# A change to a kernel

A Trainium2 kernel in raw Bass. Each change is traced through the code before it is run; then its result is given, and at the end why.

## The inputs

From the reference program:

~~~python
D_MODEL = 1024
BATCH = 1
SEQ = 256
DEPTH = 2
MEM_LEN = 256
EPS = 1e-6
Q_BLOCK = 128
A_HEADS = 8
A_QK_DIM = 64
A_V_DIM = 2 * A_QK_DIM
A_WIDTH = A_HEADS * A_V_DIM
B_WIDTH = D_MODEL // 2
CONV_W = 3
C_HEADS = 12
C_DIM = 128
C_WIDTH = C_HEADS * C_DIM
X_HEADS = 4
X_DIM = 128
X_WIDTH = X_HEADS * X_DIM
EVEN_MIX = A_WIDTH + B_WIDTH + X_WIDTH
ODD_MIX = C_WIDTH + X_WIDTH
EVEN_IN = 4 * A_WIDTH + 4 * B_WIDTH + 2 * X_WIDTH
ODD_IN = 4 * C_WIDTH + C_HEADS + 2 * X_WIDTH
N_EVEN = (DEPTH + 1) // 2
N_ODD = DEPTH // 2
HG_HEADS = 4
HG_DK = 128
HG_DV = 128
HG_WIDTH = HG_HEADS * HG_DK
HG_CHUNK = 32
CV_CH = D_MODEL - HG_HEADS * HG_DV
CV_K = 31
IN_COLS = 4 * HG_WIDTH + 2 * CV_CH
POOL_WINDOWS = (2, 4, 8, 16)
POOL_GROUPS = len(POOL_WINDOWS)
POOL_CH = D_MODEL // POOL_GROUPS
XA_HEADS = 4
XA_DH = D_MODEL // XA_HEADS
D_FF = -(-(8 * D_MODEL) // (3 * 256)) * 256
ALPHA = (2 * DEPTH) ** 0.25
BETA = (8 * DEPTH) ** -0.25
LN_EPS = 1e-5
RMS_EPS = 1e-6
def setup_inputs(seed=0):
    out = dict(first_inputs(seed))
    for name, value in second_inputs(seed + 1).items():
        if name != "x":
            out[name + "_2"] = value
    return out
def setup_inputs(seed=0):
    import zlib
    import numpy as np
    out = dict(_drawn_inputs(seed))
    spreads = {}
    factors = {'e_norm_g': 3.073,
     'e_a_q_norm_g': 8.0,
     'e_a_k_norm_g': 8.0,
     'e_a_out_norm_g': 7.713,
     'e_b_conv_b': 8.0,
     'e_x_q_norm_g': 8.0,
     'e_x_k_norm_g': 8.0,
     'e_mem_norm_g': 8.0,
     'o_norm_g': 8.0,
     'o_c_q_norm_g': 8.0,
     'o_c_k_norm_g': 8.0,
     'o_x_q_norm_g': 8.0,
     'o_x_k_norm_g': 8.0,
     'o_mem_norm_g': 8.0,
     'lb_param_2': 6.399,
     'mem_ln_g_2': 8.0,
     'mem_ln_b_2': 5.507,
     'hg_norm_g_2': 8.0,
     'cv_b_2': 64.0,
     'cv_ln_g_2': 200.0,
     'cv_ln_b_2': 200.0,
     'pool_scale_2': 8.0}
    for name, (base, spread) in spreads.items():
        noise = np.random.default_rng([zlib.crc32(name.encode()), seed]).standard_normal(out[name].shape)
        drawn = base * np.exp(spread * noise) if base else spread * noise
        out[name] = __import__('jax').numpy.asarray(drawn.astype(out[name].dtype))
    for name, factor in factors.items():
        out[name] = (out[name] * factor).astype(out[name].dtype)
    return out
~~~

## The kernel

This version passes the check below. Parts that the changes do not touch are left out, as marked.

~~~python
from contextlib import ExitStack
import numpy as np
import concourse.bass as bass
from concourse import mybir
F32 = mybir.dt.float32
F32R = mybir.dt.float32r
ALU = mybir.AluOpType
ACT = mybir.ActivationFunctionType
AX = mybir.AxisListType
P = 128
SEQ = 256
D = 1024
# ... lines 13 to 34 left out
UNIT0, BANK0 = {}, {}
_u = _k = 0
for _name, _kind, _n in PHASES:
    UNIT0[_name], BANK0[_name] = _u, _k
# ... lines 39 to 57 left out
HEADS = ([("A", h) for h in range(A_HEADS)] + [("X", h) for h in range(X_HEADS)]
# ... lines 59 to 71 left out
    phase, before, count, out_name = BESIDE[name]
# ... lines 73 to 83 left out
    if kind == "A":
        return BANK0["e_beside"] + 2 * (hd // 4) + 2
    return BANK0["o_nat"] + (16, 22, 26)[hd // 4]
def z_unit(kind, hd):
    if kind == "A":
        return BANK0["e_nat"] + 14
    if kind == "X":
        return BANK0["e_nat"] + 15 if hd < 2 else BANK0["e_beside"] + 13
    return BANK0["o_nat"] + (13 + hd // 2 if kind == "Y" else (17, 18, 23, 24, 27, 28)[hd // 2])
# ... lines 93 to 99 stand in the diff
    GCOL[_n] = _c
    _c += _r
for _n, _r in G2_ROWS:
    GCOL[_n] = _c
    _c += _r
G2_N = _c - 16
GCOL["cv_w"] = _c
G3_N = CV_K * 4
G_N = _c + G3_N
POWS = [("mem", 2), ("x", 2), ("mk_e", 8), ("aq", 32), ("ak", 32), ("xq_e", 8), ("h1", 2), ("mk_o", 8),
        ("cq", 24), ("xq_o", 8), ("ck_0", 16), ("ck_1", 8), ("mem2_0", 1), ("mem2_1", 1), ("hg", 8)]
# ... lines 111 to 113 left out
POW_AT, POW_N = {}, {}
_c = 0
for _i, (_n, _w) in enumerate(POWS):
    POW_AT[_n] = (_c, _w)
    POW_N[_n] = _i + 1
    _c += _w
POW_W = _c
TURNS = [("mem", 4), ("x", 4), ("h1", 4), ("h2", 4), ("mem2", 4), ("mix0", 4), ("xa0", 4), ("mix1", 4), ("xa1", 4)]
# ... lines 122 to 126 left out
def turned(name, groups=None):
    return TURN_AT[name] + (dict(TURNS)[name] if groups is None else groups)
# ... lines 129 to 147 left out
def build_program(nc, t, out):
    with ExitStack() as ctx:
        def sb(name, words, dt=F32):
            return ctx.enter_context(nc.sbuf_tensor(name, [P, words], dt))
        def sem(name):
            return ctx.enter_context(nc.semaphore(name))
# ... lines 154 to 160 left out
        nat = sb("nat", 14 * D)
        mkv = sb("mkv", 4 * D)
        att = sb("att", 4992)
        cst = sb("cst", C_N)
        gT = sb("gT", G_N)
        bc = sb("bc", 1)
        qs = sb("qs", 5)
        pow_in, pow_out = sb("pow_in", POW_W), sb("pow_out", POW_W)
# ... lines 169 to 173 left out
        bank = [ctx.enter_context(nc.psum_tensor(f"bank{i}", [P, 512], F32)) for i in range(8)]
# ... lines 175 to 189 left out
        def tv(ap):
            return ap.rearrange("p (k n) -> p k n", n=SEQ)
        hv = two(h[:, :], D)
        uh, ul, yh_, yl_ = tv(u_hi), tv(u_lo), tv(y_hi[:, :]), tv(y_lo[:, :])
        nrm = two(att[:, 0:2 * D], D)
        memA = tv(mkv[:, 2 * D:4 * D])
        MKT = tv(mkv[:, 0:D])
        MV = two(mkv[:, D:2 * D], 512)
        KT2 = tv(mkv[:, 0:2 * D])
        V2 = two(mkv[:, 2 * D:4 * D], D)
        def region(at, w):
            return two(nat[:, at:at + 2 * w], w)
        eQ, eK, eV, eZ = (region(2048 * i, D) for i in range(4))
        eXQ, eXZ = region(8192, 512), tv(nat[:, 9216:10240])
        eBH, eBC, eBB, eBZ = (tv(nat[:, 10240 + 1024 * i:11264 + 1024 * i]) for i in range(4))
        MKN = region(6144, 512)
        oQ, oK, oV = (region(3072 * i, 1536) for i in range(3))
        oZ = tv(nat[:, 9216:12288])
        oXQ, oXZ = region(12288, 512), tv(nat[:, 13312:14336])
        HA, HG, HQ, SF, SN = (tv(nat[:, 1024 * i:1024 * i + 1024]) for i in range(5))
        HV, GG = region(5120, 512), region(6144, 512)
        LF, HB, KT = (tv(nat[:, 7168 + 1024 * i:8192 + 1024 * i]) for i in range(3))
        KN, STM = region(0, 512), region(1024, 512)
        ON, SQ = region(3072, 512), region(4096, 512)
        STATE = nat[:, 10240:14336].rearrange("p (n w) -> p n w", w=512)
# ... lines 215 to 221 stand in the diff
        PSC = nat[:, 4096:5120]
        SG, HF = nat[:, 6144:7168], nat[:, 7168:8192]
        PM = nat[:, 8192:9728].rearrange("p (g n) -> p g n", n=384)
        PW = tv(nat[:, 9728:11776])
        PT_ = tv(att[:, 2 * D:4 * D])
        KT1 = tv(nat[:, 11776:13824])
        MLG, MLB = nat[:, 12288:13312], nat[:, 13312:14336]
        qk = [att[:, 512 * i:512 * i + 512] for i in range(2)]
        Sb = [att[:, 1024 + 768 * i:1792 + 768 * i] for i in range(2)]
        pT = [att[:, 2560 + 512 * i:3072 + 512 * i] for i in range(2)]
        ys = [att[:, 3584 + 512 * i:4096 + 512 * i] for i in range(2)]
        tp = att[:, 4608:4992]
        rows = nat[:, 13312:13696]
        msq = nat[:, 7168:8192]
# ... lines 236 to 246 left out
        cfl, cft = att[:, 3584:3840], att[:, 3840:4096]
        cfs, cfo = att[:, 4096:4352], att[:, 4352:4608]
# ... lines 249 to 252 left out
        lbs = small[:, 144:148]
        decay = small[:, 148:180]
        epsc = small[:, 180:181]
        w_landed = [sem("w_landed0"), sem("w_landed1")]
        hi_done, lo_done = sem("hi_done"), sem("lo_done")
        half_done, row0_done = sem("half_done"), sem("row0_done")
        bank_out = sem("bank_out")
        evacuated = sem("evacuated")
        x_in, cst_in, mem2_in = [sem("x_in0"), sem("x_in1")], sem("cst_in"), sem("mem2_in")
# ... lines 262 to 268 stand in the diff
        dve_step, act_step, pool_step = sem("dve_step"), sem("act_step"), sem("pool_step")
        gains_t, gains_ready = sem("gains_t"), sem("gains_ready")
        lam_sum, lam_exp = sem("lam_sum"), sem("lam_exp")
        nrm_ready = sem("nrm_ready")
        tT, tV, tL = sem("tT"), sem("tV"), sem("tL")
        memG_v, memG_ready = sem("memG_v"), sem("memG_ready")
        memA_in, ln_done, mem_ln_in = sem("memA_in"), sem("ln_done"), sem("mem_ln_in")
        mkn_ready, mk_t, mk_ready = sem("mkn_ready"), sem("mk_t"), sem("mk_ready")
        conv_ready, conv_hi, conv_lo = sem("conv_ready"), sem("conv_hi"), sem("conv_lo")
        qk_ready = sem("qk_ready")
        gate_ready = sem("gate_ready")
        h_ready = sem("h_ready")
        cf_split, cf_mm, cf_act, cf_dve, cum_mm, cum_ready = (
            sem(n) for n in ("cf_split", "cf_mm", "cf_act", "cf_dve", "cum_mm", "cum_ready"))
# ... lines 283 to 291 stand in the diff
        lb_exp, lb_sub = sem("lb_exp"), sem("lb_sub")
        h_split = sem("h_split")
        gate_part, gate_on, up_part, up_sum = (sem(n) for n in ("gate_part", "gate_on", "up_part", "up_sum"))
        pm_mm, pm_ev, pm_out, pw_scaled = sem("pm_mm"), sem("pm_ev"), sem("pm_out"), sem("pw_scaled")
        stored = sem("stored")
        block = ctx.enter_context(nc.Block())
        @block.sync
        def _(sp):
# ... lines 300 to 370 left out
            def row(r0, c, src, width=P):
                sp.dma_start(rows[r0:r0 + src.shape[0], c:c + width], src).then_inc(rows2_in, 16)
            row(0, P, t["e_b_conv_w"][0].rearrange("w (k p) -> (w k) p", p=P))
            row(12, P, t["e_b_conv_b"][0].rearrange("(k p) -> k p", p=P))
            for i, name in enumerate(("cv_b_2", "cv_ln_g_2", "cv_ln_b_2")):
                row(16 + 4 * i, P, t[name][0].rearrange("(k p) -> k p", p=P))
            row(28, P, t["lb_param_2"].rearrange("w (k p) -> (w k) p", p=P))
            for i, name in enumerate(("e_a_q_norm_g", "e_a_k_norm_g")):
                row(40 + i, P, t[name], 64)
                row(40 + i, P + 64, t[name], 64)
            for i, name in enumerate(("e_x_q_norm_g", "e_x_k_norm_g", "o_c_q_norm_g", "o_c_k_norm_g",
                                      "o_x_q_norm_g", "o_x_k_norm_g")):
                row(42 + i, P, t[name])
# ... lines 384 to 389 stand in the diff
            load(1, False, 4, t["e_w_mem_kv"][0][512:1024, 512:1024].rearrange("(k p) n -> p k n", p=P))
            w = t["e_w_in"][0]
            u = pairs(4, w, 0, 8)
            u = pairs(u, w, 6144, 2)
            u = pairs(u, w, 3072, 4)
            u = k8(u, w, 6656, 1)
            u = pairs(u, w, 2048, 4)
            u = k8(u, w, 4096, 8)
# ... lines 398 to 414 left out
            u = UNIT0["ab_t"]
# ... lines 416 to 440 left out
        def _(pe):
# ... lines 442 to 446 left out
            def k8_unit(slot, bk, xh, xl, wait_lo, wait_bank, fresh=None, between=None):
                for half in range(2):
                    if fresh is not None:
                        pe.wait_ge(tL, fresh[half])
# ... lines 451 to 453 left out
                    if half == 0 and wait_bank is not None:
                        pe.wait_ge(evacuated, wait_bank)
# ... lines 456 to 462 left out
            def row_unit(slot, part, banks, xh, xl, wait_lo, wait_bank, fresh=None, between=None):
                for half in range(2):
                    if fresh is not None:
                        pe.wait_ge(tL, fresh[half])
# ... lines 467 to 469 left out
                    for m in range(2):
                        if part == 0 and half == 0 and wait_bank is not None:
                            pe.wait_ge(evacuated, wait_bank + m)
# ... lines 473 to 508 left out
            def down_unit(slot, kt, wait_lo, first, last, banks=DOWN, wait_bank=None, between=None):
# ... lines 510 to 523 left out
                for half in range(2):
# ... lines 525 to 527 left out
                    for m in range(2):
                        xs = slice(P * m, P * m + P)
                        for n in range(2):
                            at = 2048 * slot + 1024 * half + 512 * n
                            if wait_bank is not None and half == 0 and m == 1 and n == 1:
                                pe.wait_ge(evacuated, wait_bank)
# ... lines 534 to 543 left out
            def turn_pairs(src, count, banks=(6, 7)):
                for _ in range(count):
                    n = turn_n[0]
                    turn_n[0] += 1
                    if n >= 4:
                        pe.wait_ge(tL, n - 1)
# ... lines 550 to 555 left out
            def turn_tile(src, m):
                for kh in range(2):
                    n = turn_n[0]
                    turn_n[0] += 1
                    pe.wait_ge(tL, n - 3)
# ... lines 561 to 580 left out
            def turn_mk(n):
                pe.wait_ge(mkn_ready, n)
                pe.wait_ge(tL, turn_n[0])
# ... lines 584 to 588 left out
            def st_turn_qk(g):
# ... lines 590 to 592 left out
                if hd == 0:
                    pe.wait_ge(qk_ready, {"A": 1, "X": 2, "Y": 3, "C": 4}[kind])
# ... lines 595 to 608 left out
            def st_scores(g):
# ... lines 610 to 613 left out
                if kind == "G":
                    pe.wait_ge(evacuated, BANK0["xq0" if g < 32 else "xq1"] + hd + 1)
                if kind in "XY" and hd == 0:
                    pe.wait_ge(mk_ready, 1 if kind == "X" else 2)
# ... lines 618 to 631 left out
                elif kind == "C":
                    b = bank[SC[pr]]
                    row = pick[0:12, hd:hd + 1].to_broadcast([12, P])
# ... lines 635 to 664 left out
            def st_values(g):
# ... lines 666 to 682 left out
                if kind in "AC" and hd % 2 == 0:
                    pe.wait_ge(evacuated, v_unit(kind, hd))
# ... lines 685 to 704 left out
            def attention(name):
                lo, hi = PASS[name]
                for s in range(lo, hi + LAG):
# ... lines 708 to 719 left out
                    elif kind == "DN":
                        if j == 0:
                            pe.wait_ge(evacuated, BANK0[phase] + before + count)
# ... lines 723 to 751 left out
            def ffn(name, layer):
# ... lines 753 to 762 left out
                def gate_up(off, lo_w, ev_w, up_w, fresh=None):
                    for half in range(2):
                        if fresh is not None:
                            pe.wait_ge(tL, fresh[half])
                        pe.wait_ge(lo_done, lo_w + half)
                        if half == 0:
                            pe.wait_ge(evacuated, ev_w)
# ... lines 770 to 787 left out
                def gate_up_tiles(lo_w, ev_w, up_w, fresh, between):
                    slots = (base % 2, (base + 1) % 2)
                    banks = ((0, 1), (6, 7))
                    pe.wait_ge(tL, fresh[0])
                    pe.wait_ge(evacuated, ev_w)
# ... lines 793 to 799 left out
                    pe.wait_ge(tL, fresh[1])
# ... lines 801 to 859 left out
                down_unit(u % 2, 2 * ((FFN_STEPS - 1) % 2), 2 * u + 1, False, True)
            pe.wait_ge(id_in, 16)
            pe.wait_ge(mrow_in, 16)
            pe.transpose(bank[5][:, 0:8], rows[0:8, 0:P], ident[0:8, 0:8]).then_inc(gains_t, 1)
            for m in range(2):
                pe.wait_ge(mem_in[m], 16)
            turn_pairs(nrm, 4, (6, 7, 2, 3))
            pe.wait_ge(rows_in, 16)
# ... lines 868 to 874 stand in the diff
            row_of("e_kv", 2, yh_, yl_)
            pe.wait_ge(nrm_ready, 2)
            pe.wait_ge(memA_in, 4)
            turn_pairs(nrm, 2)
            row_of("e_kv", 3, yh_, yl_, between=lambda: turn_pairs(nrm, 2))
            row_phase("e_nat", uh, ul, 4, fresh=tuple(turned("x", n + 1) for n in range(4)))
            turn_mk(1)
            row_phase("e_nat", uh, ul, 10, 4)
# ... lines 883 to 892 left out
            row_phase("o_kv", yh_, yl_, 2, 2)
            row_phase("o_nat", uh, ul, 6, fresh=tuple(turned("h1", n + 1) for n in range(4)))
# ... lines 895 to 898 left out
            for k in range(8):
                cs = slice(12 * k, 12 * k + 12)
# ... lines 901 to 927 left out
            def key_turn():
                pe.wait_ge(hg_k, 1)
# ... lines 930 to 932 left out
                mm.then_inc(hg_tr, 1)
            def chunk_scores():
# ... lines 935 to 938 left out
                mm.then_inc(hg_st, 1)
            def state_part(n):
                if n == 0:
                    pe.wait_ge(hg_kn, 1)
                    pe.wait_ge(evacuated, BANK0["ab_nat"] + 2)
                if n >= 2:
                    pe.wait_ge(hg_s, n - 1)
# ... lines 946 to 949 left out
                mm.then_inc(hg_ds, 1)
            def chunk_out(m):
                pe.wait_ge(hg_sm, 2)
# ... lines 953 to 955 left out
                for j in range(4):
# ... lines 957 to 959 left out
                    pe.wait_ge(hg_s, n)
# ... lines 961 to 964 left out
                mm.then_inc(hg_o, 1)
            def out_turn():
                pe.wait_ge(hg_y, 1)
# ... lines 968 to 971 left out
                mm.then_inc(hg_yt, 1)
# ... lines 973 to 992 left out
            pe.wait_ge(tL, turned("mem2"))
# ... lines 994 to 1001 left out
            pe.wait_ge(hg_sm, 2)
# ... lines 1003 to 1053 left out
        def _(act):
            steps = [0]
            def mark(ins):
                ins.then_inc(act_step, 1)
                steps[0] += 1
            def hi(slot, half, landed, free):
# ... lines 1060 to 1064 left out
                act.activation(w_hi[:, at:at + 1024], w_raw[:, at:at + 1024], ACT.Copy).then_inc(hi_done, 1)
            def step(u, evac, kappa, i=None, between=None, after=None, b=None):
                v = u + 2
                i_land, i_half = (16 * i, 4 * i) if i is not None else (0, 0)
                live = i is not None or v < UNITS
                if live:
                    hi(v % 2, 0, i_land + 16 * (v // 2 + 1), i_half + (2 * u + 1))
                if between is not None:
                    between()
                act.wait_ge(half_done, i_half + (2 * u + 2))
                if evac is not None:
                    evac(kappa % 2 if b is None else b)
                if after is not None:
                    after()
                if live:
                    hi(v % 2, 1, i_land + 16 * (v // 2 + 1), i_half + (2 * u + 2))
# ... lines 1081 to 1087 left out
            def copy_out(dst, col, func=ACT.Copy):
                def go(b):
                    act.activation(dst(col), two(bank[b][:, :], SEQ), func).then_inc(evacuated, 1)
                return go
# ... lines 1092 to 1106 left out
            def row_out(dst, col, func=ACT.Copy):
                def go(m, b):
                    to = dst[:, m, 512 * col:512 * col + 512] if isinstance(col, int) else dst[:, m, bass.ds(512 * col, 512)]
                    act.activation(to, bank[b][:, :], func).then_inc(evacuated, 1)
                return go
            def scaled_out(dst):
                at = POW_AT["mem"][0]
                def go(m, b):
                    act.activation(dst[:, m, :], bank[b][:, :], ACT.Copy, scale=pow_out[:, at + m:at + m + 1])\
                        .then_inc(evacuated, 1)
# ... lines 1117 to 1151 left out
            def t_dst(r):
                return lambda c: r[:, bass.ds(2 * c, 2), :] if not isinstance(c, int) else r[:, 2 * c:2 * c + 2, :]
            hi_n = [0]
            def turned_hi(dh, g, count, banks=(6, 7)):
                for _ in range(count):
# ... lines 1157 to 1159 left out
                    for j in range(2):
                        k = 2 * (n % 4) + j
                        ins = act.activation(dh[:, k, :], bank[banks[n % len(banks)]][:, SEQ * j:SEQ * j + SEQ], ACT.Copy,
                                             scale=gT[:, g + k:g + k + 1])
                    ins.then_inc(tV, 1)
            def tile_hi(dh, m, k0=0):
                for kh in range(2):
# ... lines 1167 to 1169 left out
                    act.activation(dh[:, k0 + 4 * kh:k0 + 4 * kh + 4, P * m:P * m + P], two(bank[TURN_BANKS[n % 4]][:, :], P),
                                   ACT.Copy).then_inc(tV, 1)
# ... lines 1172 to 1181 left out
            def mem_gain(k, col):
                act.activation(yh_[:, k, :], memA[:, k, :], ACT.Copy, scale=gT[:, col + k:col + k + 1]).then_inc(memG_v, 1)
            def mk_gain(n, col):
                act.wait_ge(mk_t, n)
                for j in range(2):
                    ins = act.activation(MKT[:, 2 * j:2 * j + 2, :], tv(bank[6 + j][:, :]), ACT.Copy,
                                         scale=gT[:, col:col + 1])
# ... lines 1189 to 1191 left out
            def st_qk(g):
# ... lines 1193 to 1200 left out
                if kind in "AC":
                    kg = GCOL["ak" if kind == "A" else "ck"]
                    ins = act.activation(qk[g % 2][:, SEQ:512], bank[TRB][:, SEQ:512], ACT.Copy,
                                         scale=gT[:, kg:kg + 1])
                ins.then_inc(a_qk, 1)
            def st_exp(g):
# ... lines 1207 to 1223 left out
                else:
                    for m in range(2):
                        cs = slice(SEQ * m, SEQ * m + SEQ)
                        ins = act.activation(Sb[p][:, cs], bank[SC[p]][:, cs], ACT.Exp, bias=nmax[p][:, m:m + 1],
                                             accum_out=rsum[p][:, m:m + 1])
                ins.then_inc(a_ex, 1)
            def st_copy_p(g):
# ... lines 1231 to 1234 left out
                act.activation(pT[g % 2][:, 0:n], bank[PTB][:, 0:n], ACT.Copy).then_inc(a_pe, 1)
            def st_square(g):
# ... lines 1237 to 1241 left out
                for m in range(2):
                    if m == 1 or g > 0:
                        act.wait_ge(act_step, steps[0])
                    ins = act.activation(tp[:, 256:384], bank[OB][:, P * m:P * m + P], ACT.Square,
                                         accum_out=ssq[g % 2][:, m:m + 1])
# ... lines 1247 to 1249 left out
            def st_y_hi(g):
# ... lines 1251 to 1261 left out
                act.activation(y_hi[:, SEQ * k0:SEQ * (k0 + n)], src[:, 0:SEQ * n], ACT.Copy,
                               scale=qs[:, 4:5] if kind == "A" else 1.0).then_inc(a_yh, 1)
# ... lines 1264 to 1295 left out
            def cross(layer):
                q, o, g = f"xq{layer}", f"xo{layer}", PASS[f"x{layer}"][0]
                def query(j, between=None, after=None):
                    def scaled(b):
                        act.activation(XQT[:, 2 * j:2 * j + 2, :], tv(bank[b][:, :]), ACT.Copy,
                                       scale=float(SEQ) ** -0.5).then_inc(evacuated, 1)
# ... lines 1302 to 1319 left out
            def ffn(name, layer):
# ... lines 1321 to 1327 left out
                def gate(par, count):
                    act.wait_ge(evacuated, kb - hs + count)
# ... lines 1330 to 1365 left out
            act.dma_start(rows[32:40, 0:P], t["e_norm_g"][0].rearrange("(k p) -> k p", p=P)).then_inc(rows_in, 16)
            act.wait_ge(gains_t, 1)
            act.activation(gT[:, 0:8], bank[5][:, 0:8], ACT.Copy).then_inc(gains_ready, 1)
# ... lines 1369 to 1376 left out
            for n, b in enumerate((6, 7, 2, 3)):
                act.wait_ge(tL, n + 1)
                act.activation(memA[:, 2 * n:2 * n + 2, :], tv(bank[b][:, :]), ACT.Copy).then_inc(memA_in, 1)
            act.wait_ge(gains_t, 2)
            act.activation(gT[:, 8:16], bank[4][:, 0:8], ACT.Copy).then_inc(gains_ready, 1)
# ... lines 1382 to 1386 left out
            act.activation(gT[:, 16:G_N], bank[5][:, 0:G_N - 16], ACT.Copy).then_inc(gains_ready, 1)
# ... lines 1388 to 1408 left out
            act.activation(yh_[:, 8:12, :], eBC, ACT.Copy).then_inc(conv_hi, 1)
# ... lines 1410 to 1419 left out
            mk_gain(2, GCOL["oxk"])
# ... lines 1421 to 1427 left out
            for j in range(OUT_TAIL["o"], 7):
                step(UNIT0["o_out"] + j, None, None)
            for m in range(2):
                tile_hi(uh, m)
            step(UNIT0["o_out"] + 7, None, None)
            step(UNIT0["ab_t"], copy_out(t_dst(HA), 0), BANK0["ab_t"])
            def gate_out():
                act.wait_ge(half_done, 2 * UNIT0["ab_t"] + 4)
                copy_out(t_dst(HG), 0, ACT.Sigmoid)((BANK0["ab_t"] + 1) % 2)
            turn_step(UNIT0["ab_t"] + 1, lambda: tile_hi(yh_, 0, 8), gate_out, lambda: tile_hi(yh_, 1, 8))
            step(UNIT0["ab_t"] + 2, copy_out(t_dst(HA), 1), BANK0["ab_t"] + 2)
            step(UNIT0["ab_t"] + 3, copy_out(t_dst(HG), 1, ACT.Sigmoid), BANK0["ab_t"] + 3)
            for j in range(2):
                def forget(b, j=j):
                    act.activation(SF[:, 2 * j:2 * j + 2, :], tv(bank[b][:, :]), ACT.Sigmoid)
                    act.activation(SN[:, 2 * j:2 * j + 2, :], tv(bank[b][:, :]), ACT.Sigmoid,
                                   scale=-1.0).then_inc(evacuated, 1)
                step(UNIT0["ab_t"] + 4 + j, forget, BANK0["ab_t"] + 4 + j)
            act.wait_ge(hg_f, 1)
            act.wait_ge(evacuated, BANK0["ab_t"] + 6)
            for f in range(4):
                ins = act.activation(LF[:, f, :], SF[:, f, :], ACT.Ln, scale=oml[:, f:f + 1], bias=lb[:, f:f + 1])
            ins.then_inc(hg_ln, 1)
            step(UNIT0["ab_t"] + 6, copy_out(t_dst(HQ), 0), BANK0["ab_t"] + 6)
            act.wait_ge(hg_b, 1)
            act.activation(SF, HB, ACT.Exp)
# ... lines 1454 to 1464 stand in the diff
                    ins = act.activation(DIAG[i % 2][:, P * f:P * f + P], ident, ACT.Copy, scale=gT[:, w:w + 1])
                ins.then_inc(diag_ready, 1)
            def keys_out():
                act.wait_ge(hg_tr, 1)
                for m in range(2):
                    ins = act.activation(KN[:, m, :], bank[2 + m][:, :], ACT.Copy)
                ins.then_inc(hg_kn, 1)
# ... lines 1472 to 1481 stand in the diff
            row_of("ab_nat", 1, row_out(HV, 0), keys_out)
            for i in range(CV_PE):
                diagonals(i)
            row_of("ab_nat", 2, None)
            row_of("ab_nat", 3, row_out(GG, 0, ACT.Silu))
            among("xk0", 0, copy_out(t_dst(KT2), 0))
            among("xk0", 1, copy_out(t_dst(KT2), 1), lambda: chunk_out(0))
            among("xk0", 2, copy_out(t_dst(KT2), 2), lambda: chunk_out(1))
            among("xk0", 3, copy_out(t_dst(KT2), 3))
# ... lines 1491 to 1493 left out
            def deviation():
                act.wait_ge(cv_var, 1)
                act.activation(CR, bank[7][:, 0:SEQ], ACT.Sqrt, bias=epsc, scale=1.0 / B_W).then_inc(cv_sd, 1)
            row_of("xv0", 3, row_out(V2, 1), deviation)
            for f in range(4):
                act.wait_ge(cv_x, f + 1)
                g, b = GCOL["cv_ln_g_2"] + f, GCOL["cv_ln_b_2"] + f
                act.activation(CA[:, f, :], CA[:, f, :], ACT.Silu, scale=gT[:, g:g + 1], bias=gT[:, b:b + 1])\
                    .then_inc(cv_v, 1)
            for j in range(4):
                step(UNIT0["ab_out"] + j, None, None)
            for layer in range(2):
                if layer == 1:
                    row_stream("xv1", 0, 2, V2)
                    for c in range(4):
                        act.wait_ge(pm_mm, c + 1)
                        act.activation(PT_[:, 2 * c:2 * c + 2, :], tv(bank[2 + c][:, :]), ACT.Copy).then_inc(pm_ev, 1)
                    row_of("xv1", 2, None)
                    row_turn("xv1", 3, row_out(V2, 1), lambda: tile_hi(uh, 0), lambda: tile_hi(uh, 1))
                else:
                    beside_norm("xk1a", t_dst(KT1))
                cross(layer)
                if layer == 0:
                    beside_norm("xk1b", t_dst(KT1[:, 4:8, :]))
# ... lines 1518 to 1522 left out
        def _(pool):
# ... lines 1524 to 1527 left out
            def power(name):
                at, w = POW_AT[name]
                pool.wait_ge(pow_asked, POW_N[name])
                pool.tensor_tensor(pow_out[:, at:at + w], pow_in[:, at:at + w], mhalf[:, 0:w], ALU.pow)\
                    .then_inc(pow_done, 1)
            power("mem")
            pool.dma_start(bc[0:12, :], t["o_c_forget_b"].rearrange("a h -> h a")).then_inc(bc_in, 16)
            pool.dma_start(tp[:, 0:256], t["e_a_lambda"].rearrange("l a b -> l (a b)").to_broadcast([P, 256]))\
                .then_inc(lam_in, 16)
            for name in ("x", "mk_e", "aq", "ak", "xq_e"):
                power(name)
            for g in range(A_HEADS):
                pool.wait_ge(a_sq, g + 1)
                pool.tensor_scalar(ssq[g % 2], ssq[g % 2], 1.0 / P, EPS, ALU.mult, ALU.add).then_inc(pool_step, 1)
# ... lines 1542 to 1544 left out
            pool.dma_start(cf_raw.rearrange("p (k n) -> p k n", n=12),
                           t["o_w_in"][0][:, 6144:6156].rearrange("(k p) n -> p k n", p=P)).then_inc(cf_in, 16)
            for name in ("h1", "mk_o", "cq", "xq_o", "ck_0", "ck_1"):
                power(name)
            for n, (ap, name) in enumerate(((MLG, "mem_ln_g_2"), (MLB, "mem_ln_b_2"))):
                pool.wait_ge(a_yl, 24 + n)
                pool.dma_start(ap, t[name].rearrange("(a d) -> a d", a=1).to_broadcast([P, D])).then_inc(mem_ln_in, 16)
            pool.wait_ge(a_yl, 28)
            pool.dma_start(two(att[:, 0:2 * D], D), t["mem_2"][0].rearrange("(m p) n -> p m n", p=P))\
# ... lines 1554 to 1561 stand in the diff
            behind = {"xa0": ("xq0", 2), "ffn0": ("ffn0", 4), "xa1": ("xq1", 2), "ffn1": ("ffn1", 4)}
            def ln_rows(i, g, b):
                if i:
                    pool.wait_ge(ln_done, 2 * i)
                if LNS[i] in behind:
                    after_unit(*behind[LNS[i]])
                pool.dma_start(LNG, g.to_broadcast([P, D])).then_inc(ln_in, 16)
                pool.dma_start(LNB, b.to_broadcast([P, D])).then_inc(ln_in, 16)
            def row_of(name, layer):
                return t[name][layer:layer + 1, :]
            pool.wait_ge(hg_yl, 1)
            for i, name in enumerate(LNS):
                what = {"mix": "mix", "xa0": "xa", "xa1": "xa", "ffn": "ffn"}[name[:3]]
                ln_rows(i, row_of(f"ln_{what}_g_2", int(name[-1])), row_of(f"ln_{what}_b_2", int(name[-1])))
                if name == "ffn0":
# ... lines 1577 to 1581 left out
                    pool.dma_start(PSC, t["pool_scale_2"].to_broadcast([P, D])).then_inc(pool_in, 16)
# ... lines 1583 to 1585 left out
        def _(v):
            steps = [0]
            def mark(ins):
                ins.then_inc(dve_step, 1)
                steps[0] += 1
            def wait_own():
                v.wait_ge(dve_step, steps[0])
# ... lines 1593 to 1595 left out
            def lo(slot, half, ready):
                v.wait_ge(hi_done, ready)
                at = 2048 * slot + 1024 * half
                v.tensor_tensor(w_lo[:, at:at + 1024], w_raw[:, at:at + 1024],
                                w_hi[:, at:at + 1024].bitcast(F32), ALU.subtract).then_inc(lo_done, 1)
# ... lines 1601 to 1690 left out
            def turned_lo(dh, dl, g, count, banks=(6, 7)):
                for _ in range(count):
# ... lines 1693 to 1700 left out
                    ins.then_inc(tL, 1)
            def tile_lo(dh, dl, m, k0=0):
                for kh in range(2):
# ... lines 1704 to 1707 left out
                    v.tensor_tensor(dl[:, ks, ts], two(bank[TURN_BANKS[n % 4]][:, :], P), dh[:, ks, ts].bitcast(F32),
                                    ALU.subtract).then_inc(tL, 1)
            def mem_lo(k, n):
                g = GCOL["o_mem_norm_g"] + k
                v.wait_ge(memG_v, n + 1)
                v.scalar_tensor_tensor(yl_[:, k, :], memA[:, k, :], gT[:, g:g + 1], yh_[:, k, :].bitcast(F32),
                                       ALU.mult, ALU.subtract).then_inc(memG_ready, 1)
# ... lines 1715 to 1730 left out
            def lo_of(u, half):
                lo(u % 2, half, 2 * u + 1 + half)
# ... lines 1733 to 1806 left out
            def st_y(g):
# ... lines 1808 to 1810 left out
                v.wait_ge(evacuated, z_unit(kind, hd))
# ... lines 1812 to 1828 left out
            def st_y_lo(g):
# ... lines 1830 to 1833 left out
                if kind == "A":
                    v.scalar_tensor_tensor(y_lo[:, s], bank[YTB][:, 0:SEQ], qs[:, 4:5], y_hi[:, s].bitcast(F32),
                                           ALU.mult, ALU.subtract).then_inc(a_yl, 1)
                    return
                src = bank[OB] if kind == "G" else ys[g % 2]
                v.tensor_tensor(y_lo[:, s], src[:, 0:SEQ * n], y_hi[:, s].bitcast(F32), ALU.subtract).then_inc(a_yl, 1)
            def gated_conv(part):
                cw, cb = GCOL["e_b_conv_w"], GCOL["e_b_conv_b"]
                if part == 0:
                    v.wait_ge(evacuated, BANK0["e_beside"] + 10)
# ... lines 1844 to 1856 left out
                else:
                    v.wait_ge(evacuated, BANK0["e_beside"] + 12)
# ... lines 1859 to 1862 left out
            def attention(name):
                lo_, hi_ = PASS[name]
                for s in range(lo_, hi_ + LAG):
# ... lines 1866 to 1876 left out
                    if name == "o" and s == lo_:
                        v.wait_ge(evacuated, BANK0[phase] + before)
# ... lines 1879 to 1883 left out
                    if name == "o" and s == lo_ + 8:
                        v.wait_ge(evacuated, BANK0[phase] + 20)
# ... lines 1886 to 1893 left out
            def cross(layer):
                q, o, g = UNIT0[f"xq{layer}"], UNIT0[f"xo{layer}"], PASS[f"x{layer}"][0]
                def two_ahead(u, h=None):
                    lo_of(u + 2, 0)
                    if h is not None and h < 4:
                        st_combine(g + h)
                    if h is not None and h >= 2:
                        st_y_lo(g + h - 2)
                    lo_of(u + 2, 1)
# ... lines 1903 to 1913 left out
            def ffn(name, layer):
# ... lines 1915 to 1921 left out
                def gate_in(par, count):
                    v.wait_ge(gate_part, count)
                    both(SG, par, (0, 1)).then_inc(evacuated, 1)
# ... lines 1925 to 1968 left out
            def finish_hidden(par, count, to=None):
# ... lines 1970 to 1975 left out
                v.tensor_tensor(y_lo[:, s], f, y_hi[:, s].bitcast(F32), ALU.subtract).then_inc(h_split, 1)
# ... lines 1977 to 1989 left out
            v.wait_ge(lam_in, 16)
# ... lines 1991 to 2033 left out
            v.wait_ge(evacuated, 2)
# ... lines 2035 to 2041 left out
            v.wait_ge(evacuated, kb + 4)
# ... lines 2043 to 2046 left out
            v.wait_ge(evacuated, kb + 8)
# ... lines 2048 to 2052 left out
            v.wait_ge(evacuated, kb + 10)
# ... lines 2054 to 2059 left out
            v.tensor_tensor(yl_[:, 8:12, :], eBC, yh_[:, 8:12, :].bitcast(F32), ALU.subtract).then_inc(conv_lo, 1)
# ... lines 2061 to 2079 left out
            v.wait_ge(evacuated, BANK0["o_kv"] + 2)
# ... lines 2081 to 2087 left out
            v.tensor_tensor(cf_lo[:, :], cf_raw, cf_hi[:, :].bitcast(F32), ALU.subtract).then_inc(cf_split, 1)
# ... lines 2089 to 2091 left out
            v.wait_ge(evacuated, kb + 6)
# ... lines 2093 to 2096 left out
            v.wait_ge(evacuated, kb + 8)
            head_norm(oXQ, att[:, 2560:3584], X_HEADS, P, "xq_o")
            v.wait_ge(cf_mm, 1)
            v.wait_ge(bc_in, 16)
# ... lines 2101 to 2127 left out
                tile_ask(nrm, "mem2", m)
# ... lines 2129 to 2136 left out
            for m in range(2):
                norm_tile(nrm, "mem2", m, MLG, MLB).then_inc(nrm_ready, 1)
            stream("ab_t", 0, 1)
            lo_of(UNIT0["ab_t"] + 3, 0)
            for m in range(2):
                tile_lo(yh_, yl_, m, 8)
            lo_of(UNIT0["ab_t"] + 3, 1)
            def up(g):
                v.wait_ge(evacuated, BANK0["ab_t"] + 2 * g + 2)
                wait_own()
                fs = slice(2 * g, 2 * g + 2)
                mark(v.tensor_tensor(UP[:, fs, 30:], HA[:, fs, :], HG[:, fs, :], ALU.mult))
                done(up_ready)
            tap, tap_step = [0, 0], [0, 0, 0, 0]
            def taps(g, n):
                for _ in range(n):
                    k = tap[g]
                    if k >= CV_K - CV_PE:
                        return
                    tap[g] += 1
                    for f in (2 * g, 2 * g + 1):
                        wcol = GCOL["cv_w"] + 4 * k + f
                        ws = gT[:, wcol:wcol + 1]
                        if k == 0:
                            b = GCOL["cv_b_2"] + f
                            mark(v.tensor_scalar(CA[:, f, :], UP[:, f, 0:SEQ], ws, gT[:, b:b + 1], ALU.mult, ALU.add))
                        else:
                            v.wait_ge(dve_step, tap_step[f])
                            mark(v.scalar_tensor_tensor(CA[:, f, :], UP[:, f, k:k + SEQ], ws, CA[:, f, :],
                                                        ALU.mult, ALU.add))
                        tap_step[f] = steps[0]
            def two_ahead(u, first=None, second=None):
                lo_of(u + 2, 0)
                if first is not None:
                    first()
                lo_of(u + 2, 1)
                if second is not None:
                    second()
            def scans():
                v.wait_ge(hg_ln, 1)
# ... lines 2177 to 2193 stand in the diff
                hm = cst[:, C_HG:C_HG + P].rearrange("p (a b) -> p a b", a=1).to_broadcast([P, 4, P])
                for m in range(2):
                    v.tensor_tensor(STM[:, m, :].rearrange("p (a b) -> p a b", b=P),
                                    bank[4 + m][:, :].rearrange("p (a b) -> p a b", b=P), hm, ALU.mult).then_inc(hg_sm, 1)
            def state(n):
                v.wait_ge(hg_ds, n + 1)
                b = bank[6 + n % 2]
                if n == 0:
                    v.tensor_copy(STATE[:, 1, :], b[:, :]).then_inc(hg_s, 1)
                    return
                v.wait_ge(hg_s, n)
                for f in range(4):
                    s = slice(P * f, P * f + P)
# ... lines 2207 to 2228 stand in the diff
                wait_own()
# ... lines 2230 to 2239 stand in the diff
                wait_own()
                for j in range(2):
                    mark(v.tensor_tensor(CA[:, 2 * j:2 * j + 2, :], CA[:, 2 * j:2 * j + 2, :], tv(bank[4 + j][:, :]), ALU.add))
                done(conv_ready)
            tu, nu, ku, vu = (UNIT0[n] for n in ("ab_t", "ab_nat", "xk0", "xv0"))
            mark(v.memset(UP, 0.0))
            up(0)
            taps(0, 2)
            two_ahead(tu + 2, lambda: taps(0, 2))
            taps(0, 1)
            two_ahead(tu + 3, lambda: taps(0, 2))
            up(1)
# ... lines 2252 to 2263 stand in the diff
            two_ahead(nu + 1, lambda: taps(0, 1))
            masked_scores()
            state(0)
            lo_of(nu + 4, 0)
            taps(0, 2)
            state(1)
            lo_of(nu + 4, 1)
            taps(1, 2)
            state(2)
            lo_of(nu + 5, 0)
            taps(0, 2)
            state(3)
            lo_of(nu + 5, 1)
            taps(1, 2)
            state(4)
            lo_of(ku + 2, 0)
# ... lines 2280 to 2291 stand in the diff
            taps(0, 2)
            two_ahead(vu, lambda: taps(1, 4))
            taps(0, 2)
            lo_of(vu + 3, 0)
            y_low()
            taps(0, CV_K)
            lo_of(vu + 3, 1)
            taps(1, CV_K)
            conv_sum()
# ... lines 2301 to 2304 left out
            mark(v.tensor_tensor(CA, CA, CR.rearrange("p (a b) -> p a b", a=1).to_broadcast([P, 4, SEQ]), ALU.subtract))
# ... lines 2306 to 2316 left out
            mark(v.tensor_copy(yh_[:, 4:8, :], CA))
            wait_own()
            v.tensor_tensor(yl_[:, 4:8, :], CA, yh_[:, 4:8, :].bitcast(F32), ALU.subtract).then_inc(conv_lo, 1)
# ... lines 2320 to 2389 left out
~~~

## The check

Each version is built for the chip and then run in the instruction-level simulator with its race detector on. The run must end, and the outputs must be finite and agree with the reference within bounds. A version can fail by a data race, a semaphore race, a deadlock, NaN or inf, wrong values, a read of memory that it has not written, or a refusal by the build. The simulator fills memory that was never written with NaN and refuses most reads of bytes that still belong to an earlier tile.

## Change 1, to the kernel above

~~~diff
--- before.py
+++ after.py
@@ -93,7 +93,7 @@
 G1_ROWS = [("e_mem_norm_g", 8), ("e_norm_g", 8)]
 G2_ROWS = [("e_b_conv_w", 12), ("e_b_conv_b", 4), ("cv_b_2", 4), ("cv_ln_g_2", 4), ("cv_ln_b_2", 4),
            ("lb_param_2", 12), ("aq", 1), ("ak", 1), ("exq", 1), ("exk", 1), ("cq", 1), ("ck", 1),
-           ("oxq", 1), ("oxk", 1), ("ag", 1), ("o_norm_g", 8), ("o_mem_norm_g", 8)]
+           ("oxq", 1), ("oxk", 1), ("ag", 1), ("o_norm_g", 8), ("o_mem_norm_g", 8), ("hg_norm_g_2", 4)]
 GCOL = {}
 _c = 0
 for _n, _r in G1_ROWS:
@@ -215,7 +215,6 @@
         UP = att[:, 0:4 * (SEQ + 30)].rearrange("p (k n) -> p k n", n=SEQ + 30)
         CA, CS = tv(att[:, 1152:2176]), tv(att[:, 2176:3200])
         CR = att[:, 3200:3456]
-        HGB = att[:, 3456:3968]
         DIAG = [att[:, 3968 + 512 * i:4480 + 512 * i] for i in range(2)]
         LNG, LNB = nat[:, 0:D], nat[:, D:2 * D]
         XQT = tv(nat[:, 2048:4096])
@@ -262,7 +261,7 @@
         mem_in, id_in = [sem("mem_in0"), sem("mem_in1")], sem("id_in")
         rows2_in, ff_a, ff_b = sem("rows2_in"), sem("ff_a"), sem("ff_b")
         mrow_in, first_in = sem("mrow_in"), sem("first_in")
-        rows_in, bc_in, lam_in, hgb_in = sem("rows_in"), sem("bc_in"), sem("lam_in"), sem("hgb_in")
+        rows_in, bc_in, lam_in = sem("rows_in"), sem("bc_in"), sem("lam_in")
         cf_in, pool_in, ln_in = sem("cf_in"), sem("pool_in"), sem("ln_in")
         init_done = sem("init_done")
         pow_asked, pow_done = sem("pow_asked"), sem("pow_done")
@@ -283,9 +282,9 @@
         a_tr, a_qk, a_sc, a_mx, a_ex, a_pn, a_pt, a_pe, a_pv, a_sq, a_rp, a_yn, a_yt, a_yh, a_yl = (
             sem(n) for n in ("a_tr", "a_qk", "a_sc", "a_mx", "a_ex", "a_pn", "a_pt", "a_pe", "a_pv",
                              "a_sq", "a_rp", "a_yn", "a_yt", "a_yh", "a_yl"))
-        hg_f, hg_ln, hg_b, hg_e, hg_k, hg_tr, hg_kn, hg_st, hg_sm, hg_ds, hg_s, hg_o, hg_on, hg_y, hg_yt, \
+        hg_f, hg_ln, hg_b, hg_e, hg_k, hg_tr, hg_kn, hg_st, hg_sm, hg_ds, hg_s, hg_o, hg_on, hg_sq, hg_y, hg_yt, \
             hg_yh, hg_yl = (sem("hg_" + n) for n in ("f", "ln", "b", "e", "k", "tr", "kn", "st", "sm", "ds",
-                                                      "s", "o", "on", "y", "yt", "yh", "yl"))
+                                                      "s", "o", "on", "sq", "y", "yt", "yh", "yl"))
         cv_mu, cv_c, cv_var, cv_sd, cv_x, cv_v = (sem("cv_" + n) for n in ("mu", "c", "var", "sd", "x", "v"))
         up_ready = sem("up_ready")
         diag_ready, diag_used = sem("diag_ready"), sem("diag_used")
@@ -384,6 +383,7 @@
             row(48, P, t["e_a_out_norm_g"])
             for i, name in enumerate(("o_norm_g", "o_mem_norm_g")):
                 row(49 + 8 * i, P, t[name][0].rearrange("(k p) -> k p", p=P))
+            row(65, P, t["hg_norm_g_2"][0].rearrange("(k p) -> k p", p=P))
             row(0, 2 * P, t["cv_w_2"][0].rearrange("w o (k p) -> (w o k) p", p=P))
             load(0, False, 2, t["e_w_mem_kv"][0][0:512, 512:1024].rearrange("(k p) n -> p k n", p=P))
             sp.dma_start(hv[:, 1], t["x"][0][P:SEQ, :]).then_inc(x_in[1], 16)
@@ -868,7 +868,7 @@
             pe.transpose(bank[4][:, 0:8], rows[32:40, 0:P], ident[32:40, 32:40]).then_inc(gains_t, 1)
             for j in range(2):
                 row_of("e_kv", j, yh_, yl_, fresh=(turned("mem", 2 * j + 1), turned("mem", 2 * j + 2)))
-            pe.wait_ge(rows2_in, 16 * 20)
+            pe.wait_ge(rows2_in, 16 * 21)
             pe.transpose(bank[5][:, 0:G2_N], rows[0:G2_N, P:2 * P], ident[0:G2_N, 0:G2_N])
             pe.transpose(bank[5][:, G2_N:G2_N + G3_N], rows[0:G3_N, 2 * P:384], ident[0:G3_N, 0:G3_N])\
                 .then_inc(gains_t, 1)
@@ -1454,11 +1454,11 @@
             act.activation(KT, HB, ACT.Exp, scale=-1.0)
             act.activation(decay, HB.rearrange("p k (n c) -> p (k n) c", c=HG_CHUNK)[:, :, HG_CHUNK - 1], ACT.Exp)\
                 .then_inc(hg_e, 1)
+            step(UNIT0["ab_t"] + 7, copy_out(t_dst(HQ), 1), BANK0["ab_t"] + 7)
             for f in range(4):
                 ins = act.activation(SN[:, f, :], SN[:, f, :], ACT.Copy, scale=oml[:, f:f + 1])
             act.wait_ge(hg_b, 2)
             act.activation(LF, LF, ACT.Exp).then_inc(hg_e, 1)
-            step(UNIT0["ab_t"] + 7, copy_out(t_dst(HQ), 1), BANK0["ab_t"] + 7)
             def diagonals(i):
                 for f in range(4):
                     w = GCOL["cv_w"] + 4 * (CV_K - CV_PE + i) + f
@@ -1472,10 +1472,17 @@
             def chunk_out(m):
                 act.wait_ge(hg_o, m + 1)
                 act.activation(ON[:, m, :], bank[2 + m][:, :], ACT.Copy).then_inc(hg_on, 1)
+                at = POW_AT["hg"][0] + 4 * m
+                for f in range(4):
+                    fs = slice(P * f, P * f + P)
+                    ins = act.activation(SQ[:, m, fs], bank[2 + m][:, fs], ACT.Square, accum_out=pow_in[:, at + f:at + f + 1])
+                ins.then_inc(hg_sq, 1)
             def y_hi_out():
                 act.wait_ge(hg_yt, 1)
-                for j in range(2):
-                    act.activation(yh_[:, 2 * j:2 * j + 2, :], tv(bank[2 + j][:, :]), ACT.Copy).then_inc(hg_yh, 1)
+                for f in range(4):
+                    g = GCOL["hg_norm_g_2"] + f
+                    act.activation(yh_[:, f, :], bank[2 + f // 2][:, SEQ * (f % 2):SEQ * (f % 2) + SEQ], ACT.Copy,
+                                   scale=gT[:, g:g + 1]).then_inc(hg_yh, 1)
             def among(phase, j, evac, between=None, after=None):
                 step(UNIT0[phase] + j, evac, BANK0[phase] + j, between=between, after=after)
             row_of("ab_nat", 0, None)
@@ -1554,8 +1561,6 @@
                 .then_inc(mem2_in, 16)
             power("mem2_0")
             power("mem2_1")
-            pool.wait_ge(tL, turned("mem2"))
-            pool.dma_start(HGB, t["hg_norm_g_2"].to_broadcast([P, 512])).then_inc(hgb_in, 16)
             power("hg")
             def after_unit(name, j):
                 pool.wait_ge(half_done, 2 * (UNIT0[name] + j) + 2)
@@ -2177,17 +2182,19 @@
                 for f in range(4):
                     mark(v.tensor_tensor_scan(HB[:, f, :], cst[:, C_SCAN:C_SCAN + SEQ], LF[:, f, :], 0.0, ALU.mult, ALU.add))
                 done(hg_b)
+            def chunk_rest():
                 hb4 = HB.rearrange("p k (n c) -> p (k n) c", c=HG_CHUNK)
                 lf4 = LF.rearrange("p k (n c) -> p (k n) c", c=HG_CHUNK)
                 mark(v.tensor_tensor(lf4, hb4[:, :, HG_CHUNK - 1:HG_CHUNK].to_broadcast([P, 32, HG_CHUNK]), hb4,
                                      ALU.subtract))
                 done(hg_b)
             def decayed():
+                v.wait_ge(hg_e, 1)
+                v.wait_ge(evacuated, BANK0["ab_t"] + 8)
+                mark(v.tensor_tensor(HQ, HQ, SF, ALU.mult))
                 v.wait_ge(hg_e, 2)
                 mark(v.tensor_tensor(LF, LF, SN, ALU.mult))
                 mark(v.tensor_tensor(KT, KT, SN, ALU.mult))
-                v.wait_ge(evacuated, BANK0["ab_t"] + 8)
-                mark(v.tensor_tensor(HQ, HQ, SF, ALU.mult))
                 done(hg_k)
             def masked_scores():
                 v.wait_ge(hg_st, 1)
@@ -2207,22 +2214,16 @@
                     ins = v.scalar_tensor_tensor(STATE[:, n + 1, s], STATE[:, n, s], decay[:, 8 * f + n:8 * f + n + 1],
                                                  b[:, s], ALU.mult, ALU.add)
                 ins.then_inc(hg_s, 1)
-            def gate_scale():
-                v.wait_ge(hgb_in, 16)
-                v.wait_ge(evacuated, BANK0["ab_nat"] + 4)
-                mark(v.tensor_tensor(GG, GG, HGB.rearrange("p (a b) -> p a b", a=1).to_broadcast([P, 2, 512]), ALU.mult))
             hg_at, hg_w = POW_AT["hg"]
             def out_squares():
-                v.wait_ge(hg_on, 2)
-                mark(v.tensor_tensor(SQ, ON, ON, ALU.mult))
-                wait_own()
+                v.wait_ge(hg_sq, 2)
                 o = pow_in[:, hg_at:hg_at + hg_w]
-                mark(v.tensor_reduce(o, nat[:, 4096:5120].rearrange("p (a b) -> p a b", b=P), AX.X, ALU.add))
-                wait_own()
                 mark(v.tensor_scalar(o, o, 1.0 / P, EPS, ALU.mult, ALU.add))
                 ask("hg")
             def out_norm():
                 v.wait_ge(pow_done, POW_N["hg"])
+                v.wait_ge(hg_on, 2)
+                v.wait_ge(evacuated, BANK0["ab_nat"] + 4)
                 on3 = nat[:, 3072:4096].rearrange("p (a b) -> p a b", b=P)
                 r3 = pow_out[:, hg_at:hg_at + hg_w].rearrange("p (a b) -> p a b", b=1).to_broadcast([P, 8, P])
                 mark(v.tensor_tensor(on3, on3, r3, ALU.mult))
@@ -2230,10 +2231,11 @@
                 mark(v.tensor_tensor(ON, ON, GG, ALU.mult))
                 done(hg_y)
             def y_low():
-                v.wait_ge(hg_yh, 2)
-                for j in range(2):
-                    ins = v.tensor_tensor(yl_[:, 2 * j:2 * j + 2, :], tv(bank[2 + j][:, :]),
-                                          yh_[:, 2 * j:2 * j + 2, :].bitcast(F32), ALU.subtract)
+                for f in range(4):
+                    g = GCOL["hg_norm_g_2"] + f
+                    v.wait_ge(hg_yh, f + 1)
+                    ins = v.scalar_tensor_tensor(yl_[:, f, :], bank[2 + f // 2][:, SEQ * (f % 2):SEQ * (f % 2) + SEQ],
+                                                 gT[:, g:g + 1], yh_[:, f, :].bitcast(F32), ALU.mult, ALU.subtract)
                 ins.then_inc(hg_yl, 1)
             def conv_sum():
                 v.wait_ge(diag_used, CV_PE)
@@ -2252,12 +2254,15 @@
             two_ahead(tu + 4, lambda: taps(1, 2))
             taps(1, 2)
             two_ahead(tu + 5, lambda: taps(1, 2))
-            taps(1, 2)
             scans()
-            two_ahead(tu + 6, lambda: taps(1, 1))
+            lo_of(tu + 8, 0)
+            chunk_rest()
+            lo_of(tu + 8, 1)
+            taps(1, 3)
+            lo_of(tu + 9, 0)
             taps(0, 1)
+            lo_of(tu + 9, 1)
             decayed()
-            two_ahead(tu + 7)
             taps(1, 2)
             two_ahead(nu, lambda: taps(0, 2))
             taps(1, 2)
@@ -2280,12 +2285,11 @@
             taps(0, 2)
             state(5)
             lo_of(ku + 2, 1)
-            gate_scale()
-            taps(1, 1)
+            taps(1, 4)
             state(6)
             two_ahead(ku + 1, lambda: taps(0, 3), lambda: taps(1, 3))
-            two_ahead(ku + 2, lambda: taps(0, 4), lambda: taps(1, 3))
-            out_squares()
+            two_ahead(ku + 2, lambda: taps(0, 4), out_squares)
+            taps(1, 3)
             lo_of(ku + 5, 0)
             out_norm()
             lo_of(ku + 5, 1)
~~~

### Trace

1. Hunks in the diff's order.
 - `G2_ROWS` gains `("hg_norm_g_2", 4)`, which moves `G2_N`, `GCOL["cv_w"]` and `G_N`.
 - `HGB` (att 3456:3968) goes.
 - Semaphore `hgb_in` goes and `hg_sq` is added.
 - SP gains `row(65, P, ...)`, and PE waits for `16 * 21` on `rows2_in`.
 - ACT: the step of unit ab_t+7 moves before the `SN` scaling. `chunk_out` adds four Squares into `SQ` and `pow_in`. `y_hi_out` becomes four scaled copies, each incrementing `hg_yh`.
 - Pool: the `tL` wait and the HGB DMA go.
 - DVE: `scans` is split into `scans` and `chunk_rest`. `decayed` is reordered and `gate_scale` removed. `out_squares`, `out_norm` and `y_low` are rewritten, and the taps and `lo_of` calls are redistributed.

2. Row table. The old sum is 12+4+4+4+4+12 = 40, then eight single rows = 48, `ag` = 49, and 8+8 = 65. The new block is rows 65 to 68, matching `row(65, P, ...)`, and `G2_N` = 69. The source is 512 values as [4, 128]. `G3_N` = 31*4 = 124, so the two transposes fill bank 5 columns 0:193. ACT copies `G_N - 16` = 209-16 = 193 columns. `gT` is sized by `G_N` and grows by 16 bytes.

3. DMA count on `rows2_in`: 1+1+3+1+4+6+1+2+1 = 20 before and 21 now, so 336 is the complete total. The new row uses columns 128:256 and partitions 65 to 68. The conv weights sit in columns 256:384, so they do not overlap.

4. Semaphore tuple: names f, ln, b, e, k, tr, kn, st, sm, ds, s, o, on, sq, y, yt, yh, yl are 18 on both sides and in the same order.

5. Does moving ACT's step ab_t+7 deadlock? With tu = `UNIT0["ab_t"]`, the step needs `half_done` 2(tu+7)+2, so PE needs `lo_done` of unit tu+7. DVE issues that in `two_ahead(tu + 5, ...)`, before `scans()`. DVE's `lo_of(tu + 8, 0)` and `lo_of(tu + 8, 1)` need hi of tu+8. ACT does both halves in step tu+6, before `act.wait_ge(hg_b, 1)`. `lo_of(tu + 9, ...)` needs step tu+7, which now waits only for `hg_b` 1, already given by `scans`. ACT then waits for `hg_b` 2, given by `chunk_rest` before any tu+9 work. No cycle forms. Every unit is still split once: tu+8 and tu+9 by hand, then nu+2 from `two_ahead(nu, ...)`, where nu = tu+8.

6. `decayed`: `HQ` is multiplied after `hg_e` 1 (SF's Exp precedes the incrementing `decay` activation on ACT's strict FIFO) and after `evacuated` ab_t+8 (both HQ columns). `LF` and `KT` wait for `hg_e` 2, whose increment is on the LF Exp, behind the SN scalings. `done(hg_k)` closes all three. In `chunk_rest`, HB comes from marked scans closed by `done(hg_b)`. The body of `done` is left out, but its position after those scans is unchanged.

7. `chunk_out`, m=0: `ON` from bank 2, then Squares of 128 columns into nat 4096:4608, sums to pow_in at+0..3. m=1: bank 3, sums to at+4..7. The old reduce gave index m*4+f, the same order, and the width of `("hg", 8)` fits. `SQ` lies over `SN`. SN's last readers are in `decayed`, before `hg_k`, and PE's output under `hg_o` comes behind that. Could PE refill bank 2 during the Squares, since `hg_on` now fires earlier than the last read? `out_turn` waits for `hg_y`, which follows `v.wait_ge(hg_sq, 2)`. Other PE uses of banks 2 and 3 in that stretch are in left-out lines.

8. `out_squares`: `v.wait_ge(hg_sq, 2)` is met by the last Square of m=1. DVE has already issued `state(6)`, giving the `hg_s` 7 that PE needs. ACT reaches `chunk_out(1)` in `among("xk0", 2, ...)`. The mean and EPS are kept, then `ask("hg")`.

9. Removed `gate_scale` carried two waits. `hgb_in` has no reader left. `evacuated` ab_nat+4, covering GG's two row copies after HV's two, reappears in `out_norm`, as does `hg_on` 2. Pool's dropped `tL` wait stood ahead of the HGB DMA, which goes with it. The following `power("hg")` has its own `pow_asked` wait, and the later LNG/LNB loads sit behind `hg_yl`. Pool's later write over `SQ` (PSC, nat 4096:5120) is ordered through `hg_sq`, `hg_y`, `hg_yt`, `hg_yh` and `hg_yl`.

10. Value of the gain: channel f*128+p lies on partition p after the transpose, and block f is bank 2+f//2, columns 256*(f%2). That matches old `tv(bank[2+j])`. `gT` column g+f holds channels f*128... . `y_low` computes bank*g minus y_hi: one PSUM tensor input, one [P,1] scalar and one SBUF tensor, which is legal. Algebra is unchanged: ON times rsqrt times silu gate times gain.

11. Is a bank shared in `y_low`? Before, DVE waited for `hg_yh` 2, all of ACT's reads. Now f=0 starts at `hg_yh` 1 and reads bank 2 columns 0:256. ACT's f=1 copy may then be reading bank 2 columns 256:512. The same holds for bank 3 with f=2 and f=3. No line orders these pairs. The Trainium skill, on PSUM, says ScalarE and VectorE in one bank and quadrant at once collide on the chip, reads against reads included. On the simulator side, neither access writes PSUM, the bytes are disjoint, and the data are stable since `hg_yt`. A detector that needs a write on one side sees nothing. One that models every same-bank access would report it. The passing code's `act.wait_ge(tL, n + 1)` before the memA copies keeps such readers apart, so the danger is not imaginary.

12. Does some left-out wait count `hg_yh`? The printed readers are `y_low` alone. Pool uses `hg_yl`, still one increment behind all four subtractions.

13. Taps: each tap after the first waits on `tap_step[f]`. `taps(0, CV_K)` and `taps(1, CV_K)` finish both groups before `conv_sum`, so redistribution changes no sum.

14. Weighing: deadlock, counts, layout and values all close on printed lines. The riskiest new access is DVE's read of bank 2 beside ACT's f=1 read. Its data are closed by `v.wait_ge(hg_yh, f + 1)`, but the bank sharing is open. As a pair of reads it is expected not to count as a race, so a pass is somewhat likelier than a bank-conflict report (B).

Verdict before the run: it passes the check (chance of passing: 62 in 100).

### Result

The version failed with a data race.

~~~text
PsumBankConflict: PSUM bank conflict (core 0): DVE READ(bank2) and the earlier Activation READ(bank2) both use PSUM bank 2, partitions 0-31, and nothing orders them: the earlier instruction is Activation instruction #571 and engine DVE is only synchronized with Activation instructions through #570.
Prior Instruction I-8708 : ACT Activation out=[dt.float32r@y_hi_set+256:[[4096, 128], [1, 256]]] in=[dt.float32@bank2_set+256:[[512, 128], [1, 256]], 0, dt.float32@gT_set+82:[[209, 128], [1, 1]], 0] func=ActivationFunctionType.Copy  update:S[hg_yh]++1
Current Instruction I-11112 : DVE TensorScalarPtr wait:S[hg_yh]>=1 out=[dt.float32r@y_lo_set:[[4096, 128], [1, 256]]] in=[dt.float32@bank2_set:[[512, 128], [1, 256]], dt.float32@gT_set+81:[[209, 128], [1, 1]], dt.float32@y_hi_set:[[4096, 128], [1, 256]]] op0=AluOpType.mult reverse0=False op1=AluOpType.subtract reverse1=False apply_transpose=False is_tensor_scalar_addr=False is_scalar_tensor_tensor=True is_tensor_tensor_scan=False negate_second_output=False 
~~~

## Trying a fix

Step 11 found this fault. The DVE READ waits for `hg_yh` 1 and takes `bank2_set` from column 0 (f=0, gain column 81); Activation #571 reads from column 256 (f=1, column 82), while DVE is synchronized only through #570. A repair can wait for both copies of each bank.

~~~diff
--- before.py
+++ after.py
@@ -2234,5 +2234,5 @@
                 for f in range(4):
                     g = GCOL["hg_norm_g_2"] + f
-                    v.wait_ge(hg_yh, f + 1)
+                    v.wait_ge(hg_yh, 2 * (f // 2) + 2)
                     ins = v.scalar_tensor_tensor(yl_[:, f, :], bank[2 + f // 2][:, SEQ * (f % 2):SEQ * (f % 2) + SEQ],
                                                  gT[:, g:g + 1], yh_[:, f, :].bitcast(F32), ALU.mult, ALU.subtract)
~~~

Blocks 0 and 1 now wait for `hg_yh` 2, so both ACT reads of bank 2 precede DVE's; blocks 2 and 3 wait for 4, which does the same for bank 3. ACT's four increments meet both counts and need nothing from `y_low`, so no cycle appears there. What remains is a second fault hidden behind the first, likely in left-out PE uses of banks 2 and 3 during the new Squares. A pass is clearly likelier. Chance of passing: 86 in 100.

The patched version passed the check.

The run confirms that waits of 2, 2, 4, 4 on `hg_yh` close the conflict in bank 2, and no second fault showed; no run tested the bank 3 pair alone, and the patched version was not run on a chip. It cures the fault. Given up is DVE's work on one half of a bank while ACT copies the other; DVE may still read bank 2 beside ACT in bank 3. The forecast's hidden PE fault, a guess at left-out lines, did not appear.

## Why change 1 failed

The deciding rule is in the Trainium skill's PSUM page: two engines on one bank and quadrant need an order, reads against reads included, disjoint columns too. Before the change, `v.wait_ge(hg_yh, 2)` covered both whole-bank copies, so ACT had finished with both banks before DVE read either. On real overlap that page reports `PSUM_COLLISION`, status 1004 and mostly wrong data for colliding readers.

The trace in hindsight. Step 11 found the exact pair and the skill's rule, and saw that no line orders the two reads. It then left open whether the check's detector needs a write on one side, and step 14 turned that opening into an expected pass. Nothing printed supported it: the check names data races without saying that one side must write, and the PSUM page makes the unit the bank and quadrant, with neither a write nor shared bytes required.

The data argument in step 14, that `v.wait_ge(hg_yh, f + 1)` closes the data, is right but answers another question. Steps 2 to 5 recount correctly: `G2_N` 69, `G_N` 209, 21 DMAs, 18 semaphore names, and the move of unit ab_t+7 without a cycle. Step 14 rightly singled out DVE's read of bank 2 as the riskiest new access.

To carry over. When a copy out of a PSUM bank is split into several instructions with an increment each, check that the other engine's access to that bank and quadrant is ordered, before or after, against every copy from them, not only the one whose data it needs. An unordered ACT and DVE read of one bank and quadrant is a fault even with disjoint columns and no write.
